# A change to a kernel

A Trainium2 kernel in Tile. Each change is traced through the code before it is run; then its result is given, and at the end why.

## The inputs

From the reference program:

~~~python
D_MODEL = 1024
BATCH = 1
SEQ = 1024
DEPTH = 2
CTX_LEN = 256
GRID_W = 64
EPS = 1e-6
MIN_FORGET = 1e-20
D_MIX = D_MODEL
HG_HEADS = 4
HG_DIM = 64
HG_WIDTH = HG_HEADS * HG_DIM
HG_CHUNK = 64
MLA_HEADS = 6
MLA_NOPE = 64
MLA_ROPE = 32
MLA_V = 64
MLA_Q_RANK = 256
MLA_KV_RANK = 128
MLA_WIDTH = MLA_HEADS * MLA_V
NA_HEADS = 6
NA_DIM = 64
NA_WIDTH = NA_HEADS * NA_DIM
NA_WIN_R = 8
NA_WIN_C = 16
HG_IN = 5 * HG_WIDTH
MLA_IN = MLA_Q_RANK + MLA_KV_RANK + MLA_ROPE
NA_IN = 3 * NA_WIDTH
D_IN = HG_IN + MLA_IN + NA_IN
ROPE_BASE = 10000.0
Q_BLOCK = 128
N_EXPERTS = 16
EC_CAPACITY = 2
F_EXPERT = 1024
kernel_name = 'hybrid_hgrn2_mla_natten_ec_dit'
_drawn_inputs = setup_inputs
def setup_inputs(seed: int = 0) -> dict:
    key = jax.random.key(seed)
    ks = jax.random.split(key, 22)
    def nrm(k, shape, scale):
        return jax.random.normal(k, shape, jnp.float32) * scale
    return {
        'x': nrm(ks[0], (BATCH, SEQ, D_MODEL), 1.0),
        'c': nrm(ks[1], (BATCH, D_MODEL), 1.0),
        'ctx': nrm(ks[2], (BATCH, CTX_LEN, D_MODEL), 1.0),
        'c_ctx': nrm(ks[3], (D_MODEL,), 1.0),
        'ada_w': nrm(ks[4], (DEPTH, D_MODEL, 6 * D_MODEL), 0.5 * D_MODEL ** -0.5),
        'ada_b': nrm(ks[5], (DEPTH, 6 * D_MODEL), 0.02),
        'norm_mix_g': 1.0 + nrm(ks[6], (DEPTH, D_MODEL), 0.02),
        'norm_ffn_g': 1.0 + nrm(ks[7], (DEPTH, D_MODEL), 0.02),
        'w_in': nrm(ks[8], (DEPTH, D_MODEL, D_IN), D_MODEL ** -0.5),
        'hgrn_lb_logits': nrm(ks[9], (2, DEPTH, HG_WIDTH), 0.1),
        'hgrn_onorm_g': 1.0 + nrm(ks[10], (DEPTH, HG_DIM), 0.02),
        'mla_qnorm_g': 1.0 + nrm(ks[11], (DEPTH, MLA_Q_RANK), 0.02),
        'mla_w_uq': nrm(ks[12], (DEPTH, MLA_Q_RANK, MLA_HEADS * (MLA_NOPE + MLA_ROPE)), MLA_Q_RANK ** -0.5),
        'mla_kvnorm_g': 1.0 + nrm(ks[13], (DEPTH, MLA_KV_RANK), 0.02),
        'mla_w_ukv': nrm(ks[14], (DEPTH, MLA_KV_RANK, MLA_HEADS * (MLA_NOPE + MLA_V)), MLA_KV_RANK ** -0.5),
        'na_rpb': nrm(ks[15], (DEPTH, NA_HEADS, 2 * NA_WIN_R - 1, 2 * NA_WIN_C - 1), 0.1),
        'w_out': nrm(ks[16], (DEPTH, D_MIX, D_MODEL), D_MIX ** -0.5),
        'router_w': nrm(ks[17], (DEPTH, D_MODEL, N_EXPERTS), D_MODEL ** -0.5),
        'exp_w1': nrm(ks[18], (DEPTH, N_EXPERTS, D_MODEL, F_EXPERT), D_MODEL ** -0.5),
        'exp_w3': nrm(ks[19], (DEPTH, N_EXPERTS, D_MODEL, F_EXPERT), D_MODEL ** -0.5),
        'exp_w2': nrm(ks[20], (DEPTH, N_EXPERTS, F_EXPERT, D_MODEL), F_EXPERT ** -0.5),
        'final_norm_g': 1.0 + nrm(ks[21], (D_MODEL,), 0.02),
    }
def setup_inputs(seed=0):
    import zlib
    import numpy as np
    out = dict(_drawn_inputs(seed))
    spreads = {}
    factors = {'ada_b': 2.783,
     'norm_mix_g': 7.059,
     'norm_ffn_g': 5.713,
     'hgrn_lb_logits': 6.769,
     'hgrn_onorm_g': 8.0,
     'mla_qnorm_g': 8.0,
     'mla_kvnorm_g': 8.0,
     'na_rpb': 8.0,
     'final_norm_g': 2.746}
    for name, (base, spread) in spreads.items():
        noise = np.random.default_rng([zlib.crc32(name.encode()), seed]).standard_normal(out[name].shape)
        drawn = base * np.exp(spread * noise) if base else spread * noise
        out[name] = __import__('jax').numpy.asarray(drawn.astype(out[name].dtype))
    for name, factor in factors.items():
        out[name] = (out[name] * factor).astype(out[name].dtype)
    return out
~~~

## The kernel

This version passes the check below. Parts that the changes do not touch are left out, as marked.

~~~python
import numpy as np
from contextlib import ExitStack
import concourse.bass as bass
import concourse.tile as tile
from concourse import mybir
F32 = mybir.dt.float32
F32R = mybir.dt.float32r
BF16 = mybir.dt.bfloat16
I32 = mybir.dt.int32
U32 = mybir.dt.uint32
AF = mybir.ActivationFunctionType
OP = mybir.AluOpType
# ... lines 13 to 18 left out
NT = 10
# ... lines 20 to 121 left out
class Net:
# ... lines 123 to 174 left out
    def layer(self, l):
# ... lines 176 to 178 left out
        self.nq = NT if self.wc else 8
        self.A, self.SH, self.GF = self.mods[l]
        with ExitStack() as es:
# ... lines 182 to 186 left out
            nqt = self.nq * 128
# ... lines 188 to 282 left out
    def gate_rows(self, pool, n, r, name, g=None):
# ... lines 284 to 287 left out
        for h in range(2):
# ... lines 289 to 291 left out
            nc.vector.tensor_copy(sel, self.ident[:, row:row + 1].to_broadcast([128, 128]))
# ... lines 293 to 378 left out
    def project(self, es):
        nc, l, I = self.nc, self.l, self.I
        hp = es.enter_context(self.pool("hT", side="right"))
        wc, nq = self.wc, self.nq
        nqt = nq * 128
# ... lines 384 to 444 left out
        self.nav = self.dr.tile([NT, 128, 384], F32, name=f"nav{l}")
# ... lines 446 to 485 left out
        self.hv = self.dr.tile([NT, 128, 256], F32, name=f"hv{l}")
        self.gd = self.dr.tile([2, 128, nqt], F32, name=f"hgate{l}")
        if l > 0:
# ... lines 489 to 492 left out
            nc.vector.tensor_tensor(lb, lb, mx[:, :, :, None].to_broadcast([128, 2, 2, DEPTH]), op=OP.subtract)
# ... lines 494 to 496 left out
            nc.vector.tensor_tensor(lb, lb, mx[:, :, :, None].to_broadcast([128, 2, 2, DEPTH]), op=OP.mult)
# ... lines 498 to 520 left out
        tokens(256, 256, [(t, 0, emit) for t in range(NT)])
# ... lines 522 to 526 left out
        tokens(2464, 384, [(t, 0, emit_v) for t in range(NT)])
# ... lines 528 to 535 left out
        lg = lp.tile([128, 3], F32, name="lg")
        nc.sync.dma_start(lg[:, 0:2], I["qg"][l])
        nc.sync.dma_start(lg[:, 2:3], I["kg"][l])
        def hv(a):
            return a.rearrange("p (h x k) -> p h x k", h=2, x=2)
        def emit_c(t, ps):
# ... lines 542 to 570 left out
            for j in range(4):
                if j < 2 and t >= nq:
# ... lines 573 to 578 left out
                if j < 3:
                    nc.scalar.mul(s[:, :n], pt[:, :n], lg[:, j:j + 1])
# ... lines 581 to 584 left out
        tokens(1280, 416, [(t, 0 if t < nq else 256, emit_c) for t in range(NT)])
# ... lines 586 to 608 left out
    def hgrn(self, fill):
        nc, l, I = self.nc, self.l, self.I
        hg = self.hg_es.enter_context(self.pool("hg", bufs=1))
        self.St = hg.tile([128, NT, 2, 2, 128], F32, name="St")
        for hh in range(2):
            nc.gpsimd.memset(self.St.rearrange("p t c d e -> p (t c d) e")[64 * hh:64 * hh + 64, :, 64 - 64 * hh:128 - 64 * hh], 0.0)
        self.Ttot = hg.tile([128, 2, 2, NT], F32, name="Ttot")
        self.hA = self.dr.tile([NT, 128, 512], F32, name=f"hA{l}")
        self.hF = [self.dr.tile([2, 128, self.nq * 128], F32, name=f"hF{l}{d}") for d in range(2)]
# ... lines 618 to 651 left out
    def hgrn_out(self, fill):
        nc, l, I = self.nc, self.l, self.I
        St, Ttot = self.St, self.Ttot
        self.mixHd = self.dr.tile([2, 128, self.nq * 128], F32, name=f"mixH{l}")
        order = ([8, 9] + list(range(8)), [9, 8] + list(range(7, -1, -1)))
        before = {(d, cur): (o[n - 1] if n else None) for d, o in enumerate(order) for n, cur in enumerate(o)}
        with ExitStack() as es:
# ... lines 659 to 674 left out
            for t in range(NT):
                chain(0, order[0][t])
                chain(1, order[1][t])
            for t0, nt in [(4, 4), (0, 4)] + ([(8, 2)] if self.wc else []):
# ... lines 679 to 687 left out
                for c in range(2):
# ... lines 689 to 709 left out
                    nc.scalar.copy(rb[:, :2 * nt], sd[:, :2 * nt, None].to_broadcast([128, 2 * nt, 64]))
# ... lines 711 to 722 left out
    def hgrn_group(self, wk, w, t0, nt, masks):
# ... lines 724 to 726 left out
        withq = t0 < self.nq
# ... lines 728 to 784 left out
        for lev in range(HGRN_LEVELS):
# ... lines 786 to 792 left out
            if withq:
# ... lines 794 to 801 left out
                if lev < 5:
                    nc.vector.copy_predicated(
                        A[:, :nt * 128].rearrange("p (a i) -> p a i", i=32),
                        masks[:, lev][:, None, :].to_broadcast([128, nt * 4, 32]),
# ... lines 806 to 810 left out
            for d in range(2):
                od, ev = (1, 0) if d == 0 else (0, 1)
                sh = [128, 2, nb, h]
                if withq:
                    a = blk(F[d])[:, :, :, od]
                    nc.vector.tensor_tensor(a, a, tots[d][:, :, :, ev, None].to_broadcast(sh), op=OP.mult)
                a = blk(K[d])[:, :, :, ev]
                nc.gpsimd.tensor_tensor(a, a, tots[d][:, :, :, od, None].to_broadcast(sh), op=OP.mult)
# ... lines 819 to 907 left out
    def values(self, pr):
# ... lines 909 to 914 left out
        nc.vector.tensor_copy(rb, rr[:, :, None].to_broadcast([128, 2, 64]))
# ... lines 916 to 930 left out
    def na(self):
        nc, l, I = self.nc, self.l, self.I
        nq = self.nq
        with ExitStack() as es:
# ... lines 935 to 939 left out
            V = one.tile([128, NT, 384], F32, name="naV")
            prep = {}
            def prepare(c, rnd=nc.gpsimd.tensor_copy):
                sp = prep[c] = {}
                def load():
                    for nm, src, n in (("q", self.naq, nq * 128), ("k", self.nak, 1280)):
# ... lines 946 to 967 left out
                for b in (0, 2, 1):
                    t0, n = TOKB[b]
                    for hh in range(2):
                        for nm, lim in (("k", 1280), ("q", nq * 128)):
# ... lines 972 to 974 left out
            def unit(c, t, hh, pr):
# ... lines 976 to 1011 left out
                def exp():
                    if hh == 0:
                        pr["sums"] = self.sm.tile([128, 2], F32, name="sums")
                    P = st["P"] = wk.tile([128, 832], F32, name="P", tag="P", bufs=2)
# ... lines 1016 to 1024 left out
            for c in range(3):
                for t in range(nq):
# ... lines 1027 to 1044 left out
            per = 2 * nq
            for c in range(3):
                slot = [None] * per
                if c < 2:
                    for i, f in enumerate(pre[c]):
                        slot[per - 1 - len(pre[c]) + i if i else 0] = f
                bg += slot
# ... lines 1052 to 1057 left out
    def mla_loads(self, p):
        nc, l, I = self.nc, self.l, self.I
        nqt = self.nq * 128
# ... lines 1061 to 1070 left out
    def mla(self, pre):
        nc, l, I = self.nc, self.l, self.I
        nq = self.nq
        nqt = nq * 128
# ... lines 1075 to 1077 left out
        with ExitStack() as es:
            pr_ = es.enter_context(self.pool("mla_p", side="right"))
            V = pr_.tile([128, NT, 384], F32, name="mV")
# ... lines 1081 to 1135 left out
            def scores(b, j):
# ... lines 1137 to 1139 left out
                for hh in range(2):
# ... lines 1141 to 1146 left out
                    P = wk.tile([128, 512], F32, name="P", tag="P", bufs=10)
# ... lines 1148 to 1163 left out
            def end(b, part):
                nt = b.n // 128
                if part == 0:
# ... lines 1167 to 1173 left out
                    nc.scalar.copy(b.rb[:, :2 * nt], r[:, :2 * nt, None].to_broadcast([128, 2 * nt, 64]))
# ... lines 1175 to 1183 left out
            blocks = [Block(c, *q) for c in range(3) for q in cuts[c][:1] + ((TOKB[2],) if nq == NT else ()) + cuts[c][1:]]
# ... lines 1185 to 1263 left out
    def mla_project(self, es, qd, kd, V):
        nc, l, I = self.nc, self.l, self.I
        nq = self.nq
        nqt = nq * 128
# ... lines 1268 to 1302 left out
        qblocks = blocks if nq == NT else blocks[:2]
# ... lines 1304 to 1309 left out
                        s = src[b][k][:, t0:t0 + n] if nkc > 1 else src[b][:, t0:t0 + n]
                        self.mm(ps[:m, :n], W[a][:, k, c0:c0 + m], s, i == 0, i == 3 * nkc - 1)
                        i += 1
                emit(ps[:m, :n], slice(t0, t0 + n))
        def stage():
            return wk.tile([128, 512], F32, name="mst", tag="mst", bufs=4)
        def rope(i, c0, m):
            hold = {}
            def put(s, ts):
                n = ts.stop - ts.start
                nc.scalar.dma_start(qd[1][4 * i:4 * i + m // 32, :, ts].rearrange("h d n -> (h d) n"), s[:m, :n])
            def emit_a(ps, ts):
                s = stage()
                n = ts.stop - ts.start
                if ts.start < 1024:
                    nc.vector.tensor_tensor(s[:m, :n], ps, cosC[:m, ts], op=OP.mult)
                    hold[ts.start] = s
                else:
                    nc.scalar.mul(s[:m, :n], ps, SC)
                    put(s, ts)
            def emit_b(ps, ts):
                tmp = wk.tile([128, 512], F32, name="ropet", tag="ropet", bufs=2)
                nc.vector.tensor_tensor(tmp[:m], ps, sinC[:m, ts], op=OP.mult)
                s = hold[ts.start]
                nc.gpsimd.tensor_tensor(s[:m], s[:m], tmp[:m], op=OP.add)
                put(s, ts)
            up(ws["uq"], c0, m, cH, qblocks, 2, emit_a)
            up(ws["uq"], c0 + m, m, cH, blocks[:2], 2, emit_b)
        def nope(c, q, k):
            def emit_q(ps, ts):
                s = stage()
                n = ts.stop - ts.start
                nc.scalar.mul(s[:, :n], ps, SC)
                nc.scalar.dma_start(qd[0][2 * c:2 * c + 2, :, ts].rearrange("h d n -> (h d) n"), s[:, :n])
            def emit_k(ps, ts):
                s = stage()
                n = ts.stop - ts.start
                nc.vector.tensor_copy(s[:, :n], ps)
                nc.sync.dma_start(kd[2 * c:2 * c + 2, :, ts].rearrange("h d n -> (h d) n"), s[:, :n])
            if k:
                up(ws["ukv"], 128 * c, 128, vH, blocks, 1, emit_k)
            if q:
                up(ws["uq"], 128 * c, 128, cH, qblocks, 2, emit_q)
        yield stage()
        nope(0, False, True)
        rope(0, 384, 128)
        nope(0, True, False)
        yield
        nope(1, False, True)
        rope(1, 640, 64)
        yield
        nope(1, True, False)
        nope(2, True, True)
        yield
        for t in range(NT):
            ps = self.one()
            ts = slice(t * 128, t * 128 + 128)
            for m, (a, b) in enumerate(((0, 0), (0, 1), (1, 0))):
                self.mm(ps[:, :384], vH[b][:, ts], ws["ukv"][a][:, 0, 384:768], m == 0, m == 2)
            nc.scalar.copy(V[:, t], ps[:, :384])
            yield
    def w_out(self, es):
        nc, l, I = self.nc, self.l, self.I
        nq = self.nq
        self.rp = es.enter_context(self.pool("route"))
        rp = self.rp
        self.xd[l] = (self.dr.tile([L, D], F32, name=f"xd{l}"), self.dr.tile([NCTX, D], F32, name=f"xc{l}"))
        self.xn = (self.dr.tile([L, D], F32, name=f"xn{l}"), self.dr.tile([NCTX, D], F32, name=f"xnc{l}"))
        aff = rp.tile([128, NT, 16], F32, name="aff")
        self.aff = aff
        self.posT = rp.tile([128, NT, 16], F32, name="posT")
        self.aux = rp.tile([128, NT, 16, 5], BF16, name="aux")
        cst = {}
        for n, sh, dt in (("esame", [128, 128], F32), ("eless", [128, 128], F32), ("quarter", [128, 1], F32),
                          ("cbits", [128, 24], F32), ("cstep", [128, 24], F32), ("tokid", [128, 10, 2], F32)):
            cst[n] = rp.tile(sh, dt, name=n)
            nc.sync.dma_start(cst[n], I[n])
        cst["slot"] = rp.tile([128, 2, 128], BF16, name="slot")
        cst["esameR"] = rp.tile([128, 128], F32R, name="esameR")
        nc.vector.tensor_copy(cst["esameR"], cst["esame"])
# ... lines 1390 to 1396 stand in the diff
            ww = e2.enter_context(self.pool("wos"))
            wk = e2.enter_context(self.pool("wok", bufs=2))
            for k in range(len(self.WH), 8):
                self.wo_load(ww, k, f"woH{k}", f"woL{k}")
            WH, WL = self.WH, self.WL
            rw = gp.tile([128, 8, 16], F32, name="rw")
            nc.sync.dma_start(rw, I["rw"][l])
            iota = gp.tile([128, 2, 128], F32, name="iota")
            nc.sync.dma_start(iota, I["iota"])
            nc.vector.tensor_copy(cst["slot"], iota)
            esum = gp.tile([128, 16], F32, name="esum")
            nc.sync.dma_start(esum, I["esum"])
            gA = {}
            rA, rS = {}, {}
            def router(r):
                rA[r] = gp.tile([128, 8, 32], F32, name=f"rA{r}")
                nc.gpsimd.memset(rA[r][:, :, 16:], 0.0)
                rS[r] = gp.tile([128, 16], F32, name=f"rS{r}")
                tmp = gp.tile([128, 8, 16], F32, name="rtmp", tag="rtmp")
                ones = gp.tile([128, 128], F32, name="ones", tag="ones")
                nc.gpsimd.memset(ones, 1.0)
                sh = [128, 8, 16]
                nc.gpsimd.tensor_tensor(rA[r][:, :, :16], rw, self.A[:, 1, r, :, None].to_broadcast(sh), op=OP.mult)
                nc.gpsimd.tensor_tensor(tmp, rw, self.SH[:, 1, r, :, None].to_broadcast(sh), op=OP.mult)
                ps = self.one()
                for k in range(8):
                    self.mm(ps[:, :16], ones, tmp[:, k], k == 0, k == 7)
                nc.vector.tensor_copy(rS[r], ps[:, :16])
            order = ([8, 9] if self.wc else []) + list(range(8))
            for t in order:
                r = 0 if t < 8 else 1
                rows = slice(t * 128, t * 128 + 128) if t < 8 else slice((t - 8) * 128, (t - 7) * 128)
                mH = wk.tile([128, 8, 128], F32R, name="mH", tag="mH")
                mL = wk.tile([128, 8, 128], F32R, name="mL", tag="mL")
                for m, c in ((self.mixH, 0), (self.mixN, 5), (self.mixM, 2)):
                    cs = slice(c, c + m.shape[1])
                    self.split(mH[:, cs], mL[:, cs], self.mix0[t] if c == 0 and t in self.mix0 else m[:, :, t * 128:(t + 1) * 128])
                xt = wk.tile([128, 1024], F32, name="xt", tag="xt")
                nc.sync.dma_start(xt, self.x_src(l, t))
                pss = []
                for hf in range(2):
                    cs = slice(hf * 512, hf * 512 + 512)
                    ps = self.wide()
                    m = 0
                    for k in range(8):
                        for a, b in ((mH, WH), (mL, WH), (mH, WL)):
                            self.mm(ps, a[:, k], b[k][:, cs], m == 0, m == 23)
                            m += 1
                    pss.append(ps)
                if not gA:
                    for i in streams[::-1]:
                        gA[i] = self.gate_rows(gp, 2, i, f"gA{i}")
                        router(i)
                tmp = wk.tile([128, 1024], F32, name="tmp", tag="tmp", bufs=1)
                for hf, ps in enumerate(pss):
                    cs = slice(hf * 512, hf * 512 + 512)
                    nc.vector.tensor_tensor(tmp[:, cs], ps, gA[r][:, cs], op=OP.mult)
                    nc.vector.tensor_tensor(xt[:, cs], xt[:, cs], tmp[:, cs], op=OP.add)
                nc.sync.dma_start(self.xd[l][r][rows], xt)
                xT = wk.tile([128, 8, 128], F32, name="xT", tag="xT", bufs=1)
                for hf in range(2):
                    pt = self.one()
                    for k in range(4):
                        nc.tensor.transpose(pt[:, k * 128:(k + 1) * 128], xt[:, (4 * hf + k) * 128:(4 * hf + k + 1) * 128], self.ident)
                    (nc.vector.tensor_copy if hf else nc.scalar.copy)(
                        xT[:, 4 * hf:4 * hf + 4].rearrange("p a b -> p (a b)"), pt)
                pl = self.one()
                for k in range(8):
                    p = 32 * (k % 4)
                    self.mm(pl[p:p + 32, :128], rA[r][:, k], xT[:, k], k < 4, k >= 4, tile_position=(0, p))
                pz = wk.tile([128, 128], F32, name="pz", tag="pz")
                nc.scalar.copy(pz, pl[:, :128])
                self.mm(pl[:, 128:144], pz, esum, True, True)
                xn, rs = self.norm_rows(wk, xt)
                nc.sync.dma_start(self.xn[r][rows], xn)
                nc.vector.scalar_tensor_tensor(lg[:, t], pl[:, 128:144], rs, rS[r], op0=OP.mult, op1=OP.add)
                if t == 9:
                    self.softmax(lg, 8, 2)
                    ctx = self.route(8, 2, 32)
                if self.wc and t < 8:
                    for _ in range(4):
                        next(ctx, None)
            self.softmax(lg, 0, 7)
            self.softmax(lg, 7, 1)
# ... lines 1481 to 1489 left out
        if f"aff{l}" in self.dbg:
            nc.sync.dma_start(self.dbg[f"aff{l}"], aff[:, :nq])
            nc.sync.dma_start(self.dbg[f"pos{l}"], self.posT[:, :nq])
    def softmax(self, lg, t0, nt):
        nc, rp = self.nc, self.rp
        z, a = lg[:, t0:t0 + nt], self.aff[:, t0:t0 + nt]
        m = rp.tile([128, 8], F32, name="rmx", tag="rmx", bufs=2)[:, :nt]
        sh = [128, nt, 16]
        if nt == 1:
            s = rp.tile([128, 1], F32, name="rsum", tag="rsum")
# ... lines 1500 to 1504 left out
        nc.vector.tensor_reduce(m, z, op=OP.max, axis=AX.X)
        nc.vector.tensor_tensor(z, z, m[:, :, None].to_broadcast(sh), op=OP.subtract)
        nc.scalar.activation(a, z, AF.Exp)
        nc.vector.tensor_reduce(m, a, op=OP.add, axis=AX.X)
        nc.vector.reciprocal(m, m)
        nc.vector.tensor_tensor(a, a, m[:, :, None].to_broadcast(sh), op=OP.mult)
    def route(self, t0, nt, k):
        nc, rp, cst = self.nc, self.rp, self.cst
        P = nt * 16
        a16 = self.aff[:, t0:t0 + nt].rearrange("p t e -> p (t e)")
        pt = self.one()
        nc.tensor.transpose(pt[:P, :128], a16, self.ident)
        S = rp.tile([128, 128], F32, name="S", tag="S")[:P]
        nc.vector.tensor_copy(S, pt[:P, :128])
        def small(nm, n, dt=F32):
            return rp.tile([128, n], dt, name=nm, tag=nm)[:P]
        junk = small("rjunk", 128)
        part = small("rpart", 128, I32)
        over = [small(f"rover{r}", 128, BF16) for r in range(3)]
        hi, lo, low = small("rhi", 128), small("rlo", 128), small("rlow", 128)
        cur, inc, base, cnt, m3 = small("cur", 1), small("incf", 1), [small("cbase0", 3), small("cbase1", 3)], small("cnt", 4, F32R), small("m3", 3)
        nc.vector.tensor_scalar(part, S.bitcast(I32), 14, None, op0=OP.logical_shift_right)
        nc.vector.tensor_copy(hi, part)
        nc.vector.tensor_scalar(part, S.bitcast(I32), 16383, None, op0=OP.bitwise_and)
        nc.vector.tensor_copy(lo, part)
        nc.vector.memset(inc, 0.0)
        nc.vector.tensor_copy(cnt[:, 3:4], inc)
        def digits(src, n, start):
            nc.vector.memset(cur, start)
            nc.vector.tensor_scalar(base[(n - 1) % 2], cst["cbits"][:P, 3 * n - 3:3 * n], start, None, op0=OP.add)
            for s in range(n - 1, -1, -1):
                b = base[s % 2]
                for r in range(3):
                    nc.vector.scalar_tensor_tensor(over[r], src, inc, b[:, r:r + 1].to_broadcast([P, 128]), op0=OP.subtract, op1=OP.is_ge,
                                                   accum_out=cnt[:, r:r + 1])
                pc = self.one()
                self.mm(pc[:P, :4], cst["esameR"][:P, :P], cnt, True, True)
                nc.vector.tensor_tensor(cur, cur, inc, op=OP.add)
                if s:
                    nc.vector.tensor_scalar(base[(s - 1) % 2], cst["cbits"][:P, 3 * s - 3:3 * s], cur, None, op0=OP.add)
                nc.vector.scalar_tensor_tensor(m3, pc[:P, :3], float(k) - 0.5, cst["cstep"][:P, 3 * s:3 * s + 3], op0=OP.is_ge,
                                               op1=OP.mult, accum_out=inc)
                yield s
            nc.vector.tensor_tensor(cur, cur, inc, op=OP.add)
        yield from digits(hi, 8, 0.0)
        nc.vector.memset(inc, 0.0)
        nc.vector.tensor_scalar(low, hi, cur, 32768.0, op0=OP.is_gt, op1=OP.mult)
        nc.vector.tensor_scalar(junk, hi, cur, None, op0=OP.is_equal)
        nc.vector.scalar_tensor_tensor(junk, lo, 1.0, junk, op0=OP.add, op1=OP.mult)
        nc.vector.tensor_tensor(low, low, junk, op=OP.add)
        yield from digits(low, 7, 1.0)
        gt = rp.tile([128, 128], F32, name="gt", tag="rhi")[:P]
        eq = rp.tile([128, 128], F32, name="eq", tag="rlo")[:P]
        c2 = rp.tile([128, 2], F32, name="c2", tag="c2")[:P]
        nc.vector.tensor_scalar(gt, low, cur, None, op0=OP.is_gt, op1=OP.add, accum_out=c2[:, 0:1])
        nc.vector.tensor_scalar(eq, low, cur, None, op0=OP.is_equal, op1=OP.add, accum_out=c2[:, 1:2])
        pc = self.one()
        self.mm(pc[:P, 0:2], cst["eless"][:P, :P], c2, True, False)
        self.mm(pc[:P, 1:2], cst["esame"][:P, :P], c2[:, 0:1], False, True)
        yield
        sg = rp.tile([128, 128], F32, name="sg", tag="rjunk")[:P]
        sc = rp.tile([128, 128], F32, name="scn", tag="scn")[:P]
        nc.vector.tensor_tensor_scan(sg, gt, gt, 0.0, op0=OP.add, op1=OP.bypass)
        nc.vector.tensor_tensor_scan(sc, eq, eq, 0.0, op0=OP.add, op1=OP.bypass)
        rest = rp.tile([128, 128], F32, name="grest", tag="grest")
        src = a16
        for i in range(3):
            g = self.aux[:, t0:t0 + nt, :, 2 + i].rearrange("p t e -> p (t e)")
            nc.vector.tensor_copy(g, src)
            if i < 2:
                nc.vector.tensor_tensor(rest[:, :P], src, g, op=OP.subtract)
                src = rest[:, :P]
        off = rp.tile([128, 2], F32, name="off", tag="off")[:P]
        nc.vector.tensor_copy(off, pc[:P, 0:2])
        nc.vector.scalar_tensor_tensor(sg, sg, off[:, 0:1], gt, op0=OP.add, op1=OP.mult)
        nc.vector.scalar_tensor_tensor(sc, sc, off[:, 1:2], eq, op0=OP.add, op1=OP.mult)
        nc.vector.tensor_tensor(sc, sc, sg, op=OP.add)
        pt = self.one()
        nc.tensor.transpose(pt[:, :P], sc, self.ident[:P, :P])
        nc.vector.tensor_copy(self.posT[:, t0:t0 + nt].rearrange("p t e -> p (t e)"), pt[:, :P])
# ... lines 1585 to 1592 stand in the diff
        v = rp.tile([128, 8], F32, name="slv", tag="slv", bufs=8)
        nc.vector.tensor_copy(v[:, :5], ps[:, :5])
        idx = rp.tile([128, 2], I32, name="idx", tag="idx", bufs=8)
        nc.vector.scalar_tensor_tensor(idx[:, 0:1], v[:, 1:2], 128.0, v[:, 0:1], op0=OP.mult, op1=OP.add)
        if r:
            nc.vector.scalar_tensor_tensor(idx[:, 1:2], idx[:, 0:1], 4.0, cst["quarter"], op0=OP.mult, op1=OP.add)
        nc.vector.tensor_tensor(v[:, 5:6], v[:, 2:3], v[:, 3:4], op=OP.add)
        nc.vector.tensor_tensor(v[:, 6:7], v[:, 5:6], v[:, 4:5], op=OP.add)
        return v[:, 6:7], idx
    def moe(self):
        nc, l, I = self.nc, self.l, self.I
        wc = self.wc
        streams = [(0, 0, 8, 128)] + ([(1, 8, 2, 32)] if wc else [])
        nx = 160 if wc else 128
        with ExitStack() as es:
            end = l == DEPTH - 1
            raws = es.enter_context(self.pool("raw", bufs=NRAW if wc else NRAW1))
            high = es.enter_context(self.pool("high", bufs=NHIGH if wc else NHIGH1))
            wk = es.enter_context(self.pool("moe", bufs=2))
            width = 1280 if wc else 1024
            turn = [0]
            def load(nm, e, pool=None):
                first = e == 0 and nm == "w1"
                out = []
                for i in range(4):
                    raw = (pool or raws).tile([128, 2, 1024], F32, name="ew", tag=f"ew{i}" if pool else "ew")
                    nc.sync.dma_start(raw, I[nm][l, e, i * 256:(i + 1) * 256].rearrange("(k p) f -> p k f", p=128))
                    for k in range(2):
                        H = high.tile([128, 1024], F32R, name="ewH", tag="ewH")
                        Lo = high.tile([128, 1024], F32R, name="ewL", tag="ewL")
                        nc.scalar.copy(H, raw[:, k])
                        turn[0] += 1
                        (nc.gpsimd if first or turn[0] % 6 == 0 else nc.vector).tensor_tensor(
                            Lo, raw[:, k], H.bitcast(F32), op=OP.subtract)
                        out.append((H, Lo, raw[:, k]))
                return out
            def quarters(d):
                return d.rearrange("n (q c) -> (n q) c", q=4)
            def fetch(e):
                st = []
                for r, t0, nt, k in streams:
                    gate, idx = self.slots(e, r, t0, nt)
                    g = wk.tile([128, 256 if r else 1024], F32, name="xg", tag=f"xg{r}", bufs=XB if end else 2)
                    nc.gpsimd.indirect_dma_start(out=g, out_offset=None, in_=quarters(self.xn[1]) if r else self.xn[0],
                                                 in_offset=bass.IndirectOffsetOnAxis(ap=idx[:, r:r + 1], axis=0))
                    st.append((r, k, gate, idx, g))
                return st
            def turned(st, cuts=1):
                out = []
                for r, k, gate, idx, g in st:
                    x = wk.tile([128, 8, k], F32, name="xT", tag=f"xT{r}", bufs=1 + r)
                    if r:
                        pt = self.one()
                        for j in range(2):
                            nc.tensor.transpose(pt[:, j * 128:(j + 1) * 128], g[:, j * 128:(j + 1) * 128], self.ident)
                        for z, op in ((self.A, OP.mult), (self.SH, OP.add)):
                            nc.vector.tensor_tensor(
                                x.rearrange("p (q j) t -> p j q t", j=2),
                                pt[:, :256].rearrange("p (j q t) -> p j q t", j=2, q=4) if op is OP.mult else x.rearrange("p (q j) t -> p j q t", j=2),
                                z[:, 1, 1].rearrange("p (q j) -> p j q", j=2)[:, :, :, None].to_broadcast([128, 2, 4, 32]), op=op)
                        out.append([x[:, i] for i in range(8)])
                        continue
                    H = wk.tile([128, 8, k], F32R, name="xH", tag="xH")
                    Lo = wk.tile([128, 8, k], F32R, name="xL", tag="xL")
                    for half in range(2):
                        pt = self.one()
                        for q in range(4):
                            dc = 4 * half + q
                            nc.tensor.transpose(pt[:, q * k:(q + 1) * k], g[:k, dc * 128:(dc + 1) * 128], self.ident[:k, :k])
                        for q in range(4):
                            dc = 4 * half + q
                            a, s = self.A[:, 1, r, dc:dc + 1], self.SH[:, 1, r, dc:dc + 1]
                            if q % 2:
                                nc.scalar.activation(x[:, dc], pt[:, q * k:(q + 1) * k], AF.Identity, scale=a, bias=s)
                            else:
                                nc.vector.tensor_scalar(x[:, dc], pt[:, q * k:(q + 1) * k], a, s, op0=OP.mult, op1=OP.add)
                        if cuts == 2:
                            z = slice(4 * half, 4 * half + 4)
                            self.split(H[:, z], Lo[:, z], x[:, z])
                    if cuts == 1:
                        self.split(H, Lo, x)
                    out.append((H, Lo))
                return out
            def product(W, xs):
                ps = [self.wide() for _ in xs + xs[:1]]
                H, Lo = xs[0]
                for k0 in range(0, 8, CTXK):
                    for k in range(k0, k0 + CTXK):
                        WH, WL, _ = W[k]
                        for hf in range(2):
                            cs = slice(hf * 512, hf * 512 + 512)
                            for m, (a, w) in enumerate(((H, WH), (Lo, WH), (H, WL))):
                                self.mm(ps[hf], a[:, k], w[:, cs], k + m == 0, k == 7 and m == 2)
                    for k in range(k0, k0 + CTXK if len(xs) > 1 else k0):
                        for q in range(4):
                            self.mm(ps[2][32 * q:32 * q + 32, :256], xs[1][k], W[k][2][:, q * 256:q * 256 + 256], k == 0, k == 7,
                                    tile_position=(0, 32 * q))
                return [ps[0], ps[1]] + [p[:, :256] for p in ps[2:]]
            spans = [slice(0, 512), slice(512, 1024)] + ([slice(1024, 1280)] if wc else [])
            def act_turned(act):
                H = wkB.tile([128, 8, 128], F32R, name="aH", tag="aH", bufs=AB if end else 2)
                Lo = wkB.tile([128, 8, 128], F32R, name="aL", tag="aL", bufs=AB if end else 2)
                for half in range(2):
                    pt = self.one()
                    for q in range(4):
                        nc.tensor.transpose(pt[:, q * 128:(q + 1) * 128], act[:, half * 512 + q * 128:half * 512 + (q + 1) * 128],
                                            self.ident)
                    ks = slice(4 * half, 4 * half + 4)
                    self.split(H[:, ks].rearrange("p a b -> p (a b)"), Lo[:, ks].rearrange("p a b -> p (a b)"), pt)
                out = [(H, Lo)]
                if wc:
                    pt = self.one()
                    for q in range(2):
                        nc.tensor.transpose(pt[:, q * 128:(q + 1) * 128], act[:, 1024 + q * 128:1152 + q * 128], self.ident)
                    c = wkB.tile([128, 2, 4, 32], F32, name="aC", tag="aC")
                    nc.vector.tensor_copy(c.rearrange("p j q t -> p (j q t)"), pt[:, :256])
                    out.append([c[:, k % 2, k // 2] for k in range(8)])
                return out
            def last_norm(x):
                junk = wkB.tile([128, 1024], F32, name="junk", tag="junk", bufs=1)
                ss = self.sm.tile([128, 1], F32, name="ss")
                nc.scalar.activation(junk, x, AF.Square, accum_out=ss)
                nc.scalar.activation(ss, ss, AF.Sqrt, scale=1.0 / D, bias=self.eps)
                nc.vector.reciprocal(ss, ss)
                nc.vector.scalar_tensor_tensor(x, x, ss, fg, op0=OP.mult, op1=OP.mult)
            def finish():
                for i in range(4):
                    rows = slice(256 * i, 256 * i + 256)
                    x = raws.tile([128, 2, 1024], F32, name="ew", tag="ew")
                    nc.sync.dma_start(x, self.xd[l][0][rows].rearrange("(k p) c -> p k c", p=128))
                    for k in range(2):
                        last_norm(x[:, k])
                        nc.sync.dma_start(self.out[256 * i + 128 * k:256 * i + 128 * k + 128], x[:, k])
            def second(e, st, act):
                aT = act_turned(act)
                final = end and e == NE - 1
                ps = product(load("w2", e), aT)
                if final:
                    row = wkB.tile([128, 1024], F32, name="row", bufs=1)
                    at = bass.IndirectOffsetOnAxis(ap=st[0][3][:, 0:1], axis=0)
                    nc.gpsimd.indirect_dma_start(out=row, out_offset=None, in_=self.xd[l][0], in_offset=at)
                    finish()
                y = wkB.tile([128, width], F32, name="y", tag="y", bufs=1)
                for p, c, i in zip(ps, spans, (0, 0, 1)):
                    gate = st[i][2]
                    nc.vector.scalar_tensor_tensor(y[:, c], p, gate, self.gF[:, c], op0=OP.mult, op1=OP.mult)
                if final:
                    nc.vector.tensor_tensor(row, row, y, op=OP.add)
                    last_norm(row)
                    nc.gpsimd.indirect_dma_start(out=self.out, in_=row, in_offset=None, out_offset=at)
                    return
                for r, k, gate, idx, g in st:
                    dst, src, ix = (self.xd[l][0], y[:, :1024], idx[:, 0:1]) if r == 0 else (
                        quarters(self.xd[l][1]), y[:, 1024:], idx[:, 1:2])
                    nc.gpsimd.indirect_dma_start(out=dst, in_=src, in_offset=None,
                                                 out_offset=bass.IndirectOffsetOnAxis(ap=ix, axis=0), compute_op=OP.add)
# ... lines 1749 to 1754 stand in the diff
            if end:
                fg = wkB.tile([128, 1024], F32, name="fg", bufs=1)
                nc.sync.dma_start(fg, bass.AP(tensor=I["fg"].tensor, offset=I["fg"].offset, ap=[[0, 128], [1, D]]))
            before = None
            for e in range(NE):
                nxt = fetch(e + 1) if e + 1 < NE else None
                p1 = product(W if e == 0 else load("w1", e), xT)
                act = wkB.tile([128, width], F32, name="act", tag="act")
                for p, c in zip(p1, spans):
                    nc.scalar.activation(act[:, c], p, AF.Silu)
                if before and (end or e + 1 < NE):
                    second(*before)
                xT_next = turned(nxt) if nxt else None
                p3 = product(load("w3", e), xT)
                for p, c in zip(p3, spans):
                    nc.vector.tensor_tensor(act[:, c], act[:, c], p, op=OP.mult)
                if e + 1 == NE and not end:
                    second(*before)
                before = e, st, act
                st, xT = nxt, xT_next
            second(*before)
def program(tc, I, out, dbg=None, stop=None):
    n = Net(tc, I, out, dbg)
    n.stop = stop
    n.run()
def kernel(**inputs):
    import concourse.bacc as bacc
    from concourse.bass_utils import run_bass_kernel_spmd
    arrays = layouts(**inputs)
    nc = bacc.Bacc("TRN2", target_bir_lowering=False, num_devices=1)
    I = {n: nc.dram_tensor(f"in_{n}", a.shape, mybir.dt.from_np(a.dtype), kind="ExternalInput").ap()
         for n, a in arrays.items()}
    out = nc.dram_tensor("out_0_dram", (L, D), F32, kind="ExternalOutput").ap()
    with tile.TileContext(nc) as tc:
        program(tc, I, out)
    r = run_bass_kernel_spmd(nc, [{f"in_{n}": a for n, a in arrays.items()}], core_ids=[0])
    return np.asarray(r.results[0]["out_0_dram"]).reshape(1, L, D)
~~~

## The check

Each version is built for the chip and then run in the instruction-level simulator with its race detector on. The run must end, and the outputs must be finite and agree with the reference within bounds. A version can fail by a data race, a semaphore race, a deadlock, NaN or inf, wrong values, a read of memory that it has not written, or a refusal by the build. The simulator fills memory that was never written with NaN and refuses most reads of bytes that still belong to an earlier tile. Tile gives a tile its slot at its first write; tiles of one tag take their slots in the order in which the code first writes them, while other ready work may be reordered; a deadlock over slots is found when the kernel is built. The race detector takes semaphore waits and drains, with what follows from them, as order. Queue order serves between TensorE's matmuls and transposes, except in the row-tile case below; on another engine it does not order a compute instruction's write after an earlier compute instruction's read, whatever the distance. It also counts as data races, when nothing orders them, two engines on one PSUM bank and 32-partition quadrant, reads included; two matmuls from different row tiles of one tiling mode into one bank and quadrant; and two Pool instructions in which different Q7 cores both read or both write the same 16 partitions, the cores being counted from each operand's start partition. A wait on an engine's compute instruction covers its earlier compute instructions. Most reads of SBUF or PSUM bytes last written under another tensor's name are refused, padding included.

## Change 1, to the kernel above

~~~diff
--- before.py
+++ after.py
@@ -1390,7 +1390,7 @@
         self.cst = cst
         nc.vector.tensor_copy(self.aux[:, :, :, 0:2], cst["tokid"][:, :, None, :].to_broadcast([128, NT, 16, 2]))
         self.gF = rp.tile([128, 1280], F32, name="gF")
-        lg = rp.tile([128, NT, 16], F32, name="lg")
+        lg = rp.tile([128, NT, 16], F32, name="lg", tag="lg")
         streams = range(2 if self.wc else 1)
         with ExitStack() as e2:
             gp = e2.enter_context(self.pool("gateA"))
@@ -1585,8 +1585,8 @@
     def slots(self, e, r, t0, nt):
         nc, rp, cst = self.nc, self.rp, self.cst
         oh = rp.tile([128, 8, 128], BF16, name="oh", tag="oh", bufs=2)[:, :nt]
-        for t in range(nt):
-            nc.vector.tensor_scalar(oh[:, t], cst["slot"][:, r], self.posT[:, t0 + t, e:e + 1], None, op0=OP.is_equal)
+        nc.vector.tensor_tensor(oh, cst["slot"][:, r, None, :].to_broadcast([128, nt, 128]),
+                                self.posT[:, t0:t0 + nt, e, None].to_broadcast([128, nt, 128]), op=OP.is_equal)
         ps = self.one()
         for t in range(nt):
             self.mm(ps[:, :5], oh[:, t], self.aux[:, t0 + t, e], t == 0, t == nt - 1)
@@ -1749,6 +1749,9 @@
             with self.tc.manual_schedule():
                 st = fetch(0)
                 xT = turned(st, 2)
+                later = self.rp.tile([128, NT, 16], F32, name="posT2", tag="lg")
+                nc.vector.tensor_copy(later, self.posT)
+                self.posT = later
             with self.pool("moefirst") if end else ExitStack() as ep:
                 W = load("w1", 0, ep if end else None)
             wkB = es.enter_context(self.pool("moeB", bufs=2))
~~~

### Trace

1. The hunks, in the diff's order.
 - Hunk 1: `lg` in pool `rp`, [128, NT, 16] F32, gets the explicit tag `"lg"`.
 - Hunk 2: in `slots`, the loop of `nt` `tensor_scalar` compares becomes one VectorE `tensor_tensor` into `oh` [128, nt, 128] BF16, from broadcasts of `cst["slot"]` (BF16) and `self.posT` (F32).
 - Hunk 3: in `moe`, after `fetch(0)` and `turned(st, 2)` inside `manual_schedule`, a tile `posT2` [128, 10, 16] F32 with tag `"lg"` takes a copy of all of `self.posT`, and `self.posT` is rebound to it.

2. Hunk 1, slot. A tile without a tag takes its name as tag, so `lg` was already under "lg". The `lg` of `project` comes from `lp`, another pool. The size is 10·16·4 = 640 bytes per partition for both tiles of the tag, so the slot does not grow.

3. Does `posT2` wait for ever for that slot? The uses of `lg` printed are `nc.vector.scalar_tensor_tensor(lg[:, t], ...)` and the three `softmax` calls, all in `w_out`. `route` reads `self.aff`, not `lg`. `posT2` is first written in `moe`, after the router results that `fetch(0)` needs. The release of `lg` depends on none of the new instructions, so no cycle forms in the printed lines, with one slot or more.

4. Hunk 2, shapes. For r = 0: t0 = 0, nt = 8. `cst["slot"][:, 0, None, :]` is [128, 1, 128], broadcast to [128, 8, 128] with a step of 0 over t. `self.posT[:, 0:8, e, None]` is [128, 8, 1], step 16 over t and step 0 over the last dim. At t = 0, 4 and 7 the value read is column 16·t + e, the same word that the pointer scalar named before. For r = 1: t0 = 8, nt = 2, columns 128 + e and 144 + e. Output `oh[:, :nt]` matches.

5. Is the mixed pair legal and exact? `rest` is already computed from an F32 and a BF16 input by `tensor_tensor`, and VectorE computes in FP32 internally. The slot numbers are shared by the old compare, with the same BF16 tile, so 1.0 and 0.0 fall in the same places. Both SBUF inputs start at partition 0, so the two-quadrant hazard in the Trainium skill's VectorE page does not arise. Neither operand is in PSUM. The matmul reads of `oh[:, t]` now depend on one write instead of several; Tile adds that semaphore, and the two buffers of `oh` stay as they were.

6. Hunk 3, order of readers. `fetch(0)` reads the old `posT`; the copy reads it too, so no overwriting occurs. `fetch(1)` through `fetch(15)` read `posT2`, written by VectorE under that name. The copy is a same-engine producer for the compares, and Tile emits the wait. For layer 0 with e = 1, columns 1, 17, ..., 113 and, for the context, 129 and 145 hold the copied values.

7. Who wrote every byte of `posT` before the whole-tile read? The write is `nc.vector.tensor_copy(self.posT[:, t0:t0 + nt].rearrange(...), pt[:, :P])` in `route`. `self.posT = rp.tile([128, NT, 16], ...)` has no memset beside it. The context call is `ctx = self.route(8, 2, 32)` under `if t == 9:`. `order` is `([8, 9] if self.wc else []) + list(range(8))`.
 - With `wc` true: t = 9 occurs, the context route writes tiles 8 and 9, and the latent route covers 0 to 7. All 160 columns are written.
 - With `wc` false: t runs over 0 to 7, `t == 9` never holds, and columns 128 to 159 get no write from this call.

8. Is there a layer with `wc` false? Its definition is left out. `self.nq = NT if self.wc else 8`, the separate `NRAW1` and `NHIGH1`, and the final path, which handles only `self.xd[l][0]` and the latent output, show that the last layer, l = 1 of DEPTH = 2, runs without the context. There `streams` in `moe` is `[(0, 0, 8, 128)]`, so nothing formerly touched columns 128 to 159; the debug dump likewise stops at `self.posT[:, :nq]`.

9. Could the left-out lines 1481 to 1489 fill those columns? They must start the latent route, and no printed line needs them to write tiles 8 and 9 in that layer. On the printed lines, the new `nc.vector.tensor_copy(later, self.posT)` reads 32 F32 words per partition never written under this layer's `posT`. They hold NaN, or bytes of some earlier tile. The latent compares use only columns 0 to 127, so outputs would not carry them, but the read itself is what the check refuses.

10. Weighing. The compare and slot reuse hold. The copy in layer 1 reads 128 unwritten bytes per partition on every schedule; layer 0 completes first without fault. The forecast is a failure by a read of memory not written; the remaining doubt is the hidden definition of `wc` and the hidden lines of `w_out`.

Verdict before the run: it reads memory that it has not written, or goes out of bounds (chance of passing: 6 in 100).

### Result

The version read memory that it had not written, or went out of bounds.

~~~text
RuntimeError: Attempt to read data for sbuf tensor posT_27692 (id: 3936) accessed memory that's potentially conflicting with
  - sum_27172 (line 1153, 
~~~

## Trying a fix

Steps 7 to 9 found this fault. The refused `posT_27692` is the source of the whole-tile copy; its 32 unwritten columns, 128 to 159, overlap `sum_27172` (the message is cut after line 1153). The copy must stop at the `self.nq` tiles that the layer routes.

~~~diff
--- before.py
+++ after.py
@@ -1751,5 +1751,5 @@
                 xT = turned(st, 2)
                 later = self.rp.tile([128, NT, 16], F32, name="posT2", tag="lg")
-                nc.vector.tensor_copy(later, self.posT)
+                nc.vector.tensor_copy(later[:, :self.nq], self.posT[:, :self.nq])
                 self.posT = later
             with self.pool("moefirst") if end else ExitStack() as ep:
~~~

Without the context, `self.nq` is 8, so the copy reads and writes columns 0 to 127, and `slots` later reads only those. With it, `self.nq` is 10 and all 160 columns are still copied. Slot sizes and the order of first writes stay as they were. The small remaining risk is a fault in the broadcast compare, or in the reused slot in the last layer, that the refused read hid. Chance of passing: 93 in 100.

The patched version passed the check.

The run confirms that limiting the copy is enough in the simulator; the patched version was not run on a chip. The patch cures the fault and gives up nothing: every tile that `slots` reads is still copied, and the compare and shared tag stay. That tiles 8 and 9 go unwritten without the context rests on left-out lines. "32 unwritten columns" "overlap `sum_27172`" says too much: the message shows a conflict, not its extent.

## Why change 1 failed

The rule comes from the stated check: most reads of bytes last written under another tensor's name are refused, this `tensor_copy`'s among them, even if nothing later uses the values. Before the change, `slots` read `posT` one tile at a time, only for the tiles in `streams`, and the debug dump stopped at `:nq`, so no printed line read past the routed tiles. A chip would likely copy stale words into columns that no later printed line uses, so only the checker objects (not run).

The trace in hindsight. Step 7 decided it, by setting the whole-tile read of `posT` against `if t == 9:` and `order`; step 8 tied it to a layer without `wc`, and step 9 followed the unwritten columns to the refusal. Step 8 inferred `wc` from its uses, as its definition is left out, and step 9 rested on the hidden lines 1481 to 1489 not filling tiles 8 and 9; the pass with the shorter copy agrees with both. Of step 9's "NaN, or bytes of some earlier tile", the message picks the earlier tile. The patched version keeps the new compare and the shared "lg" tag, so steps 3 to 6 stand in the simulator.

To carry over. When a change adds a whole-tile copy of a buffer that was read only in slices, check for each layer or branch that every slice was written under that tile's name, here tiles 8 and 9 without the context.
